# A change to a kernel

A Trainium2 kernel in Tile for eight cores. Each change is traced through the code before it is run; then its result is given, and at the end why.

## The inputs

From the reference program:

~~~python
D_MODEL = 1024
BATCH = 1
SEQ = 512
DEPTH = 1
MLA_HEADS = 8
MLA_Q_LORA = 256
MLA_KV_LORA = 256
MLA_NOPE = 64
MLA_ROPE = 32
MLA_V = 64
ROPE_THETA = 10000.0
DIL_PAIRS = ((128, 1), (512, 4), (2048, 16))
DIL_GROUPS = 3
DIL_HEADS_PER_GROUP = 4
DIL_HEAD_DIM = 128
DIL_HEADS = DIL_GROUPS * DIL_HEADS_PER_GROUP
MEM_LEN = 256
MEM_HEADS = 4
MEM_HEAD_DIM = 128
D_FF = 2816
N_BRANCHES = 3
Q_BLOCK = 128
EPS = 1e-5
ALPHA = (2 * DEPTH) ** 0.25
BETA = (8 * DEPTH) ** -0.25
MLA_OUT = MLA_HEADS * MLA_V
DIL_OUT = DIL_HEADS_PER_GROUP * DIL_HEAD_DIM
DIL_QKV = 3 * DIL_HEADS * DIL_HEAD_DIM
MEM_OUT = MEM_HEADS * MEM_HEAD_DIM
GATE_COLS = N_BRANCHES * D_MODEL
IN_SPLITS = (MLA_Q_LORA, MLA_KV_LORA, MLA_ROPE, DIL_QKV, MEM_OUT, GATE_COLS)
IN_COLS = MLA_Q_LORA + MLA_KV_LORA + MLA_ROPE + DIL_QKV + MEM_OUT + GATE_COLS
kernel_name = "hybrid_gated_mla_dilated_mem_encoder"
_first_inputs = setup_float32
_narrow_inputs = setup_float32
~~~

The reference program's inputs, by name, type and shape, before any split over the cores:

~~~text
x: bfloat16 [1, 512, 1024]
mem: bfloat16 [1, 256, 1024]
w_in: bfloat16 [1, 1024, 8736]
mla_q_norm: bfloat16 [1, 256]
mla_kv_norm: bfloat16 [1, 256]
w_uq: bfloat16 [1, 256, 768]
w_ukv: bfloat16 [1, 256, 1024]
w_mem_kv: bfloat16 [1, 1024, 1024]
w_br_mla: bfloat16 [1, 512, 1024]
w_br_dil: bfloat16 [1, 512, 1024]
w_br_mem: bfloat16 [1, 512, 1024]
w_o: bfloat16 [1, 1024, 1024]
ffn1_w_gate: bfloat16 [1, 1024, 2816]
ffn1_w_up: bfloat16 [1, 1024, 2816]
ffn1_w_down: bfloat16 [1, 2816, 1024]
ffn2_w_gate: bfloat16 [1, 1024, 2816]
ffn2_w_up: bfloat16 [1, 1024, 2816]
ffn2_w_down: bfloat16 [1, 2816, 1024]
ln1_g: bfloat16 [1, 1024]
ln1_b: bfloat16 [1, 1024]
ln2_g: bfloat16 [1, 1024]
ln2_b: bfloat16 [1, 1024]
ln3_g: bfloat16 [1, 1024]
ln3_b: bfloat16 [1, 1024]
~~~

## The kernel

This version passes the check below. Parts that the changes do not touch are left out, as marked.

~~~python
import contextlib
import numpy as np
import ml_dtypes
import concourse.bass as bass
from concourse import mybir
BF = mybir.dt.bfloat16
F32 = mybir.dt.float32
I32 = mybir.dt.int32
AF = mybir.ActivationFunctionType
OP = mybir.AluOpType
AX = mybir.AxisListType
GROUPS = [list(range(8))]
ALPHA = 2.0 ** 0.25
# ... lines 14 to 59 left out
def kernel(tc, ins, outs):
    nc = tc.nc
    V, S, G, PE, SP = nc.vector, nc.scalar, nc.gpsimd, nc.tensor, nc.sync
# ... lines 63 to 74 left out
    with contextlib.ExitStack() as es:
        W = es.enter_context(tc.sbuf_pool(name="wts", bufs=1))
        A = es.enter_context(tc.sbuf_pool(name="acts", bufs=1))
        T = es.enter_context(tc.sbuf_pool(name="tmp", bufs=2))
        P = es.enter_context(tc.psum_pool(name="ps", bufs=1))
        es.enter_context(tc.manual_schedule())
        def mmp(shape=(128, 512), dt=F32, name="mm"):
            return P.tile(list(shape), dt, name=name, tag="mm", bufs=4)
        def accp(shape=(128, 512), dt=F32, name="acc"):
            return P.tile(list(shape), dt, name=name, tag="acc", bufs=2)
        def tpp(shape=(128, 1024), dt=BF, name="tp"):
            return P.tile(list(shape), dt, name=name, tag="tp", bufs=1)
        def stp(shape=(128, 512), dt=F32, name="st"):
            return P.tile(list(shape), dt, name=name, tag="st", bufs=1)
        def mm(o, lhsT, rhs, start, stop, **k):
            return PE.matmul(o, lhsT=lhsT, rhs=rhs, start=start, stop=stop, **k)
        def evac(eng, o, i, scale=None):
            if eng == "V":
                if scale is None:
                    return V.tensor_copy(o, i)
                return V.tensor_scalar(out=o, in0=i, scalar1=scale, scalar2=None, op0=OP.mult)
            if scale is None:
                return S.copy(o, i)
            return S.activation(o, i, AF.Copy, scale=scale)
        wsrc = W.tile([128, 512], BF, name="wsrc")
        V.memset(wsrc[:], 1.0)
        epst = W.tile([128, 1], F32, name="epst")
        V.memset(epst[:], EPS)
        def preload(func):
            d = T.tile([128, 1], F32, name="preload")
            S.activation(d[:], epst[:], func)
        def warm(n, cols=512):
            ps = mmp(name="warm")
            for i in range(n):
                mm(ps[:, :cols], wsrc[:, 0:128], wsrc[:, :cols], True, True)
        hold = []
        def load(o, i, **k):
            d = SP.dma_start(out=o, in_=i, **k)
            while hold:
                tc.add_manual_dep(d.ins, hold.pop().ins.name, SYNC)
            return d
        kp = "(k p) f -> p k f"
        x_nat = W.tile([128, 4, 1024], BF, name="x_nat", tag="xw")
        xv = ins["x"][0].rearrange("(t p) d -> p t d", p=128)
        wg1 = W.tile([128, 8, 352], BF, name="wg1", tag="wg")
# ... lines 120 to 127 stand in the diff
        load(x_nat[:, 2:4, :], xv[:, 2:4, :])
        pid = SP.partition_id()
        head = pid // 2
        half = pid % 2
        pid_v = V.partition_id()
        half_v = pid_v % 2
        srcs_v = (pid_v // 2) % 2
        def load_down(i):
            wd = W.tile([128, 3, 1024], BF, name=f"wd{i}", tag="wd")
            src = ins[f"ffn{i}_w_down"][0]
            load(wd[:, 0:2, :], src[0:256, :].rearrange("(m p) d -> p m d", p=128))
            load(wd[0:96, 2, :], src[256:352, :])
            return wd
        wd1 = load_down(1)
        load(cst[:, 1:4, :], consts_d[:, 1:4, :])
        xo_nat = A.tile([64, 1024], BF, name="xo_nat")
        load(xo_nat[:], ins["x"][0].rearrange("(j r) d -> r j d", r=8)[bass.ds(pid, 1), :, :])
        eyea = W.tile([128, 128], F32, name="eyea")
        load(eyea[:], eyea_d[:])
        lnt = W.tile([128, 6, 8], BF, name="lnt")
        ln_nat = W.tile([48, 128], BF, name="ln_nat")
        for i in range(3):
            for k, nm in enumerate("gb"):
                load(ln_nat[16 * i + 8 * k:16 * i + 8 * k + 8, :], ins[f"ln{i + 1}_{nm}"][0].rearrange("(k p) -> k p", k=8))
        win = ins["w_in"][0].rearrange("(k p) c -> p k c", k=8)
        wdil = W.tile([128, 8, 9, 128], BF, name="wdil", tag="dw")
        dilv = win[:, :, 544:5152].rearrange("p k (g h c) -> p k g h c", g=9, h=4)
# ... lines 155 to 167 stand in the diff
        g_all = A.tile([128, 8, 3, 2, 32], BF, name="g_all")
        m_in = A.tile([128, 8, 64], BF, name="m_in")
# ... lines 170 to 179 stand in the diff
            inc = cc.remote_dma_broadcast_einops(o, i, remote_sem=sem, **kw)
            cc.wait_inc(sem, inc, acquire=[o if acquire is None else acquire])
        xT = W.tile([128, 8, 2, 8, 32], BF, name="xT", tag="xtw")
        def transpose_x(t):
            for h in range(2):
                tp = P.tile([128, 4, 16, 8], BF, name="tpx", tag="mm", bufs=4)
                for d in range(4):
# ... lines 187 to 198 stand in the diff
                        for dt in range(d0, d0 + 4):
# ... lines 200 to 208 stand in the diff
                k = 128 if m < 2 else 96
                ps = f.ps[m]
# ... lines 211 to 255 stand in the diff
                V.tensor_tensor(out=t1[:], in0=f.y, in1=bc(mu), op=OP.subtract)
                V.tensor_tensor(out=t1[:], in0=t1[:], in1=gb(0), op=OP.mult)
                V.reciprocal(rstd[:], rstd[:])
                V.tensor_tensor(out=t1[:], in0=t1[:], in1=bc(rstd[:]), op=OP.mult)
                r = V.tensor_tensor(out=outv, in0=t1[:], in1=gb(1), op=OP.add)
                f.t1, f.b = t1, gb(1)
# ... lines 262 to 274 stand in the diff
        transpose_x(2)
        transpose_x(3)
        rsA = fA.down("VSVS")
        tp = tpp((128, 8, 64))
        for dt in range(8):
            PE.transpose(tp[:, dt, :], xo_nat[:, 128 * dt:128 * dt + 128], ident[0:64, 0:64])
        V.tensor_copy(xoT[:], tp[:])
# ... lines 282 to 309 stand in the diff
        load(wc[:, 4:8, 0:544], win[:, 4:8, 0:544])
        cng = W.tile([128, 4], BF, name="cng")
        load(cng[:, 0:2], ins["mla_q_norm"][0].rearrange("(k p) -> p k", p=128), allow_slow_non_contiguous=True)
        load(cng[:, 2:4], ins["mla_kv_norm"][0].rearrange("(k p) -> p k", p=128), allow_slow_non_contiguous=True)
        kcs = W.tile([128, 64], F32, name="kcs")
# ... lines 315 to 323 stand in the diff
        v0 = A.tile([128, 4, 128], BF, name="v0")
        v12 = A.tile([128, 2, 2, 128], BF, name="v12")
        def select(hf):
            hv = h1all[:, hf].rearrange("p (u s b) d j -> p u s b d j", u=2, s=2)
            for u in range(2):
                V.tensor_copy(h1sel[:, :, :, hf, u, :], hv[:, u, bass.ds(half_v, 1), :, :, :].rearrange("p s b d j -> p (s b) d j"))
        def proj_kv0(hf, eng):
            pk = mmp((128, 2, 256))
            for k in range(2):
                for dt in range(8):
                    mm(pk[:, k, :], wdil[:, dt, 3 + 3 * k, :], h1all[:, hf, :, dt, :], dt == 0, dt == 7)
            evac(eng, kv0T[:, :, hf, :], pk[:])
        def proj_q(hf, pq, q):
            for dt in range(8):
                mm(pq[:, q, :], wdil[:, dt, q, :] if q < 3 else wmq[:, dt, :], h1sel[:, :, dt, hf].rearrange("p b u j -> p b (u j)"), dt == 0, dt == 7)
        def evac_q(hf, pq, eng):
            evac(eng, qT[:, :, :, hf].rearrange("p q b u j -> p q b (u j)"), pq[:].rearrange("p q (b f) -> p q b f", b=2), scale=128.0 ** -0.5)
        def proj_k(hf, eng):
            pk = mmp((128, 2, 128))
            for g in range(2):
                for dt in range(8):
                    mm(pk[:, g, :], wdil[:, dt, 4 + g, :], h1sel[:, :, dt, hf].rearrange("p b u j -> p b (u j)"), dt == 0, dt == 7)
            evac(eng, kT[:, :, :, hf].rearrange("p q b u j -> p q b (u j)"), pk[:].rearrange("p q (b f) -> p q b f", b=2))
        def proj_gate(hf, b):
            pg = mmp((128, 8, 32))
            for dt in range(8):
                mm(pg[:], wgt[:, dt, 128 * b:128 * b + 128], h1all[:, hf, :, dt, :], dt == 0, dt == 7)
# ... lines 351 to 357 stand in the diff
        proj_q(0, pq, 1)
        lnB.stats()
        h1B = lnB.finish(h1own[:, 1])
        proj_q(0, pq, 2)
        proj_q(0, pq, 3)
# ... lines 363 to 369 stand in the diff
        pc = stp((128, 5, 64))
        for t in range(5):
            k = 128 if t < 4 else 64
            o = pc[:, t, :] if t < 4 else pc[64:128, t, :]
            for dt in range(8):
                mm(o, wc[:, dt, 128 * t:128 * t + k], h1own[:, :, dt, :], dt == 0, dt == 7)
        c32 = A.tile([128, 4, 64], F32, name="c32")
        csq = A.tile([128, 4, 64], BF, name="csq")
        S.activation(csq[:], pc[:, 0:4, :], AF.Square)
        kt = A.tile([128, 64], F32, name="kt")
        V.tensor_tensor(out=kt[64:128, :], in0=pc[64:128, 4, :], in1=kcs[64:128, :], op=OP.mult)
        V.tensor_tensor(out=c32[:], in0=pc[:, 0:4, :], in1=cng[:].unsqueeze(2).to_broadcast([128, 4, 64]), op=OP.mult)
        ga = [proj_gate(0, 0)]
        pst = stp((128, 3, 64))
        for q in range(2):
            for t in range(2):
                mm(pst[:, q, :], ones_c, csq[:, 2 * q + t, :], t == 0, t == 1)
        mm(pst[64:128, 2, :], lm[64:128, :], kt[64:128, :], True, True)
        crs = A.tile([128, 128], F32, name="crs")
        S.activation(crs[:].rearrange("p (q j) -> p q j", q=2), pst[:, 0:2, :], AF.Sqrt, bias=epst[:])
        S.copy(c_own[64:128, 4, :], pst[64:128, 2, :])
        V.reciprocal(crs[:], crs[:])
        for q in range(2):
            cd = V.tensor_tensor(out=c_own[:, 2 * q:2 * q + 2, :], in0=c32[:, 2 * q:2 * q + 2, :],
                                 in1=crs[:, 64 * q:64 * q + 64].unsqueeze(1).to_broadcast([128, 2, 64]), op=OP.mult)
        xchg(c_all[:], c_own[:], repeat="R p t j -> S p R t j")
        hold.append(h1B)
        wuq = W.tile([128, 2, 128], BF, name="wuq")
        load(wuq[:, :, 0:96], ins["w_uq"][0].rearrange("(k p) c -> p k c", p=128))
        wukv = W.tile([128, 2, 128], BF, name="wukv")
# ... lines 400 to 423 stand in the diff
            g()
        select(1)
        proj_kv0(1, "S")
        pq = mmp((128, 4, 128))
        for q in range(4):
            proj_q(1, pq, q)
        evac_q(1, pq, "V")
        proj_k(1, "V")
        tp = tpp((128, 4, 128))
        for k in range(4):
            PE.transpose(tp[:, k, :], kv0T[:, 1, k // 2, 128 * (k % 2):128 * (k % 2) + 128], ident)
        evac("V", v0[:], tp[:])
        G.tensor_copy(wuq[:, :, 96:112], wuq[:, :, 80:96])
        G.tensor_copy(wuq[:, :, 112:128], wuq[:, :, 64:80])
        qx = A.tile([128, 512], F32, name="qx")
        kx = A.tile([128, 512], F32, name="kx")
        vx = A.tile([128, 4, 2, 64], BF, name="vx")
        ps = mmp()
        for k in range(2):
            mm(ps[:], wuq[:, k, :], c_all[:, :, k, :], k == 0, k == 1)
        V.tensor_tensor(out=qx[:], in0=ps[:], in1=tqs[:], op=OP.mult)
        ps = mmp()
        for k in range(2):
            mm(ps[0:64, :], wukv[:, k, 0:64], c_all[:, :, 2 + k, :], k == 0, k == 1)
        S.copy(kx[0:64, :], ps[0:64, :])
        V.tensor_copy(kx[64:128, :].rearrange("p (r j) -> p r j", r=8), c_all[64:128, :, 4, :])
        ps = mmp((128, 4, 64))
        for t in range(4):
            for e in range(2):
                for k in range(2):
                    mm(ps[64 * e:64 * e + 64, t, :], c_all[:, 2 * t + e, 2 + k, :], wukv[:, k, 64:128], k == 0, k == 1)
        V.tensor_copy(vx[:, :, 0, :], ps[:])
        S.copy(vx[:, :, 1, :], ps[:])
# ... lines 457 to 463 stand in the diff
            def s1(f):
                f.ps = mmp()
                mm(f.ps[:], qx[:, 128 * f.t:128 * f.t + 128], kx[:], True, True)
            def s2(f):
                nm = T.tile([128, 1], F32, name="nm")
                V.tensor_reduce(out=nm[:], in_=f.ps[:], axis=AX.X, op=OP.max, negate=True)
                f.pr = T.tile([128, 512], BF, name="pr", bufs=3)
                f.den = T.tile([128, 1], F32, name="den", bufs=3)
                S.activation(f.pr[:], f.ps[:], AF.Exp, bias=nm[:], accum_out=f.den[:])
            def s4(f):
                rd = T.tile([128, 1], F32, name="rd")
                V.reciprocal(rd[:], f.den[:])
                V.tensor_scalar(out=f.pr[:], in0=f.pr[:], scalar1=rd[:], scalar2=None, op0=OP.mult)
            def s5(f):
                tp = tpx((128, 4, 128))
                for k in range(4):
                    PE.transpose(tp[:, k, :], f.pr[:, 128 * k:128 * k + 128], ident)
                f.pT = T.tile([128, 4, 128], BF, name="pT")
                evac("S", f.pT[:], tp[:])
            def s7(f):
# ... lines 484 to 491 stand in the diff
                f.b = b
            def s1(f):
                b = f.b
                f.ps0, f.ps1 = mmp(), mmp()
                q = lambda g: qT[:, g, b].rearrange("p h u j -> p (h u j)")
                mm(f.ps0[:], q(0), kv0T[:, 0].rearrange("p h f -> p (h f)"), True, True)
                for g in range(2):
                    mm(f.ps1[:, 128 * g:128 * g + 128], q(1 + g), kT[:, g, b].rearrange("p h u j -> p (h u j)"), True, True)
                mm(f.ps1[:, 256:512], q(3), kmT[:], True, True)
            def s2(f):
                b = f.b
                sb = T.tile([128, 768], F32, name="sb", bufs=1)
                mx = T.tile([128, 4], F32, name="mx")
                nx = T.tile([128, 2], F32, name="nx")
                V.tensor_tensor_reduce(out=sb[:, 0:512], in0=f.ps0[:], in1=bias[:, b, 0:512], scale=1.0, scalar=-3.0e38, op0=OP.add, op1=OP.max, accum_out=mx[:, 0:1])
                V.tensor_tensor_reduce(out=sb[:, 512:768], in0=f.ps1[:, 0:256], in1=bias[:, b, 512:768], scale=1.0, scalar=mx[:, 0:1], op0=OP.add, op1=OP.max, accum_out=mx[:, 1:2])
                V.tensor_reduce(out=nx[:, 1:2], in_=f.ps1[:, 256:512], axis=AX.X, op=OP.max, negate=True)
                V.tensor_scalar(out=nx[:, 0:1], in0=mx[:, 1:2], scalar1=-1.0, scalar2=None, op0=OP.mult)
                f.pr = T.tile([128, 1024], BF, name="prd")
                f.den = T.tile([128, 2], F32, name="dend")
                S.activation(f.pr[:, 0:768], sb[:], AF.Exp, bias=nx[:, 0:1], accum_out=f.den[:, 0:1])
                S.activation(f.pr[:, 768:1024], f.ps1[:, 256:512], AF.Exp, bias=nx[:, 1:2], accum_out=f.den[:, 1:2])
            def s4(f):
                rd = T.tile([128, 2], F32, name="rdd")
                V.reciprocal(rd[:], f.den[:])
                V.tensor_scalar(out=f.pr[:, 0:768], in0=f.pr[:, 0:768], scalar1=rd[:, 0:1], scalar2=None, op0=OP.mult)
                V.tensor_scalar(out=f.pr[:, 768:1024], in0=f.pr[:, 768:1024], scalar1=rd[:, 1:2], scalar2=None, op0=OP.mult)
            def s5(f):
                tp = tpx((128, 8, 128))
                for k in range(8):
                    PE.transpose(tp[:, k, :], f.pr[:, 128 * k:128 * k + 128], ident)
                f.pT = T.tile([128, 8, 128], BF, name="pTd")
                evac("V", f.pT[:], tp[:])
            def s7(f):
                b = f.b
                po = accp((128, 2, 2, 2, 32))
                for k in range(6):
                    mm(po[:, 0], v0[:, k, :] if k < 4 else v12[:, b, k - 4, :], f.pT[:, k, :], k == 0, k == 5)
                for k in range(2):
                    mm(po[:, 1], vm[:, k, :], f.pT[:, 6 + k, :], k == 0, k == 1)
                av = a_in[:].rearrange("p (u s b) (x j) -> p u s b x j", u=2, s=2, x=4)
                for s in range(2):
# ... lines 534 to 543 stand in the diff
                for dt in range(8):
                    mm(pv[:].rearrange("p g c -> p (g c)"), h1sel[:, b, dt].rearrange("p h u j -> p (h u j)"), wdil[:, dt, 7:9, :], dt == 0, dt == 7)
                evac("V", v12[:, b], pv[:])
# ... lines 547 to 558 stand in the diff
                mm(ps[:, 0:256], wmem[:, dt, 0, :], memT[:, dt, :], dt == 0, dt == 7)
            for mt in range(2):
                for dt in range(8):
                    mm(ps[:, 256 + 128 * mt:384 + 128 * mt], memT[:, dt, 128 * mt:128 * mt + 128], wmem[:, dt, 1, :], dt == 0, dt == 7)
            evac("V", kmT[:], ps[:, 0:256])
            evac("S", vm[:], ps[:, 256:512].rearrange("p (m c) -> p m c", m=2))
        tpi = [0]
        def tpx(shape):
# ... lines 567 to 573 stand in the diff
                if i < n:
                    its[i].s1()
                    its[i].s2()
                if 0 <= i - lags[0] < n:
                    its[i - lags[0]].s4()
                if i in fills:
                    fills[i]()
                if 0 <= i - lags[1] < n:
# ... lines 582 to 589 stand in the diff
        load(wg2[:], ins["ffn2_w_gate"][0].rearrange(kp, k=8))
# ... lines 591 to 690 stand in the diff
~~~

## The check

Each version is built for the chip and then run in the instruction-level simulator with its race detector on. The run must end, and the outputs must be finite and agree with the reference within bounds. A version can fail by a data race, a semaphore race, a deadlock, NaN or inf, wrong values, a read of memory that it has not written, or a refusal by the build. The simulator fills memory that was never written with NaN and refuses most reads of bytes that still belong to an earlier tile. Tile gives a tile its slot at its first write; tiles of one tag take their slots in the order in which the code first writes them, while other ready work may be reordered; a deadlock over slots is found when the kernel is built.

## Change 1, to the kernel above

~~~diff
--- before.py
+++ after.py
@@ -120,8 +120,9 @@
         wu1 = W.tile([128, 8, 352], BF, name="wu1", tag="wu")
         cst = W.tile([128, 4, 128], BF, name="cst")
         ident, ident4, ones_d, ones_c = (cst[:, i, :] for i in range(4))
-        load(x_nat[:, 0:2, :], xv[:, 0:2, :])
         load(cst[:, 0, :], consts_d[:, 0, :])
+        load(x_nat[:, 0, :], xv[:, 0, :])
+        load(x_nat[:, 1, :], xv[:, 1, :])
         for k in range(2):
             load(wg1[:, 4 * k:4 * k + 4, :], ins["ffn1_w_gate"][0].rearrange(kp, k=8)[:, 4 * k:4 * k + 4, :])
         load(wu1[:], ins["ffn1_w_up"][0].rearrange(kp, k=8))
@@ -155,13 +156,17 @@
         def load_dil(*gs):
             for g in gs:
                 load(wdil[:, :, g, :], dilv[:, :, g, bass.ds(head, 1), :])
-        load_dil(3, 6)
+        load_dil(3, 6, 0)
         rs_in = [A.tile([128, 8, 8, 32], BF, name=f"rsin{h}") for h in range(2)]
         rs_out = [A.tile([128, 8, 8, 32], BF, name=f"rsout{h}") for h in range(2)]
         h1own = A.tile([128, 2, 8, 32], BF, name="h1own")
         h1all = A.tile([128, 2, 8, 8, 32], BF, name="h1all")
-        h2own = A.tile([128, 2, 8, 32], BF, name="h2own")
-        h2all = h1all
+        CH = ((0, 16), (16, 48), (48, 64))
+        h2own = [A.tile([128, 8, b - a], BF, name=f"h2own{a}") for a, b in CH]
+        h1flat = h1all[:].rearrange("p h r d j -> p (h r d j)")
+        h2all = [h1flat[:, 64 * a:64 * b].rearrange("p (r d j) -> p r d j", r=8, d=8) for a, b in CH]
+        rin2 = [rs_in[i][:].rearrange("p s d j -> p (s d j)")[:, 0:64 * (b - a)].rearrange("p (s d j) -> p s d j", s=8, d=8) for i, (a, b) in zip((0, 1, 0), CH)]
+        rout2 = [rs_out[i][:].rearrange("p s d j -> p (s d j)")[:, 0:64 * (b - a)].rearrange("p (s d j) -> p s d j", s=8, d=8) for i, (a, b) in zip((0, 1, 0), CH)]
         c_own = A.tile([128, 5, 64], BF, name="c_own")
         c_all = A.tile([128, 8, 5, 64], BF, name="c_all")
         g_in = A.tile([128, 8, 3, 2, 32], BF, name="g_in")
@@ -170,10 +175,13 @@
         m_all = A.tile([128, 8, 64], BF, name="m_all")
         a_in = A.tile([128, 8, 128], BF, name="a_in")
         a_all = A.tile([128, 8, 128], BF, name="a_all")
-        f_in = [A.tile([128, 256], BF, name=f"f_in{h}") for h in range(2)]
-        f_all = [h1all[:, h].rearrange("p r d j -> p r (d j)") for h in range(2)]
+        f_in = [A.tile([4 * (b - a), 256], BF, name=f"f_in{a}") for a, b in CH]
+        f_all = [c_all[0:64].rearrange("p r t j -> p (r t j)")[:, 0:2048].rearrange("p (r f) -> p r f", r=8),
+                 h1flat[:, 0:2048].rearrange("p (r f) -> p r f", r=8),
+                 h1flat[0:64, 2048:4096].rearrange("p (r f) -> p r f", r=8)]
+        opad = A.tile([128, 8, 112], BF, name="opad")
         shared = [t[:] for t in rs_out] + [h1all[:], c_all[:], g_all[:], m_all[:], a_all[:]]
-        cc = es.enter_context(tc.collective(replica_groups=GROUPS, shared_outs=shared, sems=14))
+        cc = es.enter_context(tc.collective(replica_groups=GROUPS, shared_outs=shared, sems=17))
         sems = list(cc.sems)
         def xchg(o, i, acquire=None, **kw):
             sem = sems.pop(0)
@@ -187,12 +195,12 @@
                     PE.transpose(tp[:, d], x_nat[:, t, 128 * (4 * h + d):128 * (4 * h + d) + 128], ident)
                 evac("VS"[h], xT[:, 4 * h:4 * h + 4, t // 2, :, 16 * (t % 2):16 * (t % 2) + 16].rearrange("p d r j -> p d j r"), tp[:])
         class Ffn:
-            def __init__(f, i, hf, rhs, wg, wu, wd):
-                f.i, f.hf, f.rhs, f.w, f.wd = i, hf, rhs, (wg, wu), wd
-                f.hT = T.tile([128, 3, 256], BF, name="hT")
-                f.ps, f.vv = [], []
+            def __init__(f, n, rhs, wg, wu, wd, rin, rout):
+                f.n, f.rhs, f.w, f.wd, f.rin, f.rout = n, rhs, (wg, wu), wd, rin, rout
+                f.hT = T.tile([128, 3, 8 * n], BF, name="hT")
+                f.vv = []
             def gates(f):
-                f.ps = [mmp((128, 2, 256)) for _ in range(3)]
+                f.ps = [mmp((128, 2, 8 * f.n)) for _ in range(3)]
                 for d0 in (0, 4):
                     for m in range(3):
                         k = 128 if m < 2 else 96
@@ -200,9 +208,9 @@
                             mm(f.ps[m][:k, 0, :], f.w[0][:, dt, 128 * m:128 * m + k], f.rhs(dt), dt == 0, dt == 7)
                 for m in range(3):
                     k = 128 if m < 2 else 96
-                    th = T.tile([128, 256], F32, name="th")
+                    th = T.tile([128, 8 * f.n], F32, name="th")
                     S.activation(th[:k], f.ps[m][:k, 0, :], AF.Tanh, scale=0.5)
-                    vv = T.tile([128, 256], F32, name="vv", bufs=3)
+                    vv = T.tile([128, 8 * f.n], F32, name="vv", bufs=3)
                     V.scalar_tensor_tensor(out=vv[:k], in0=th[:k], scalar=1.0, in1=f.ps[m][:k, 0, :], op0=OP.add, op1=OP.mult)
                     f.vv.append(vv)
             def up(f, m):
@@ -211,45 +219,55 @@
                 for dt in range(8):
                     mm(ps[:k, 1, :], f.w[1][:, dt, 128 * m:128 * m + k], f.rhs(dt), dt == 0, dt == 7)
                 V.tensor_tensor(out=f.hT[:k, m, :], in0=f.vv[m][:k], in1=ps[:k, 1, :], op=OP.mult)
-            def down(f, engs="SVSV"):
-                dst = rs_in[f.hf]
-                for d2 in range(4):
-                    ps = mmp((128, 2, 8, 32))
-                    for d in range(2):
+            def down(f, engs):
+                per = 2 if f.n == 32 else 4
+                for i, e in enumerate(engs):
+                    ps = mmp((128, per, 8, f.n))
+                    for d in range(per):
                         for m in range(3):
                             k = 128 if m < 2 else 96
-                            mm(ps[:, d, :, :], f.wd[:k, m, 128 * (2 * d2 + d):128 * (2 * d2 + d) + 128], f.hT[:k, m, :], m == 0, m == 2)
-                    last = evac(engs[d2], dst[:, :, 2 * d2:2 * d2 + 2, :], ps[:].rearrange("p d r j -> p r d j"))
-                xchg(rs_out[f.hf][:], dst[:], rearrange="R p S d j -> S p R d j")
+                            c = 128 * (per * i + d)
+                            mm(ps[:, d, :, :], f.wd[:k, m, c:c + 128], f.hT[:k, m, :], m == 0, m == 2)
+                    last = evac(e, f.rin[:, :, per * i:per * i + per, :], ps[:].rearrange("p d r j -> p r d j"))
+                xchg(f.rout, f.rin, rearrange="R p S d j -> S p R d j")
                 return last
-        def rs_start(res):
-            acc = accp((128, 8, 32))
+        def rs_start(res, n=32, tag="acc"):
+            acc = P.tile([128, 8, n], F32, name="acc", tag=tag, bufs=2 if tag == "acc" else 1)
             mm(acc[:], eyea[:], res, True, False)
             return acc
-        def rs_sum(acc, hf):
+        def rs_sum(acc, rout, start=False):
             for r in range(8):
-                mm(acc[:], ident4, rs_out[hf][:, r, :, :], False, r == 7)
+                mm(acc[:], ident4, rout[:, r], start and r == 0, r == 7)
+        def rs_tree(rout, res, n):
+            t4 = T.tile([128, 4, 8, n], F32, name="t4", tag="sb", bufs=1)
+            V.tensor_tensor(out=t4[:], in0=rout[:, 0:4], in1=rout[:, 4:8], op=OP.add)
+            V.tensor_tensor(out=t4[:, 0:2], in0=t4[:, 0:2], in1=t4[:, 2:4], op=OP.add)
+            V.tensor_tensor(out=t4[:, 0], in0=t4[:, 0], in1=t4[:, 1], op=OP.add)
+            V.scalar_tensor_tensor(out=t4[:, 0], in0=t4[:, 0], scalar=0.25 / ALPHA, in1=res, op0=OP.mult, op1=OP.add)
+            y = T.tile([128, 8, n], F32, name="yt", bufs=1)
+            V.tensor_scalar(out=y[:], in0=t4[:, 0], scalar1=ALPHA, scalar2=None, op0=OP.mult)
+            return y
         class Ln:
-            def __init__(f, idx, y):
-                f.idx, f.y = idx, y
-                f.ysq = T.tile([128, 8, 32], BF, name="ysq")
-                f.ybf = T.tile([128, 8, 32], BF, name="ybf")
+            def __init__(f, idx, y, n=32):
+                f.idx, f.y, f.n = idx, y, n
+                f.ysq = T.tile([128, 8, n], BF, name="ysq")
+                f.ybf = T.tile([128, 8, n], BF, name="ybf")
                 V.tensor_copy(f.ybf[:], y)
                 S.activation(f.ysq[:], f.ybf[:], AF.Square)
             def stats(f):
-                f.st = stp((128, 2, 32))
+                f.st = stp((128, 2, f.n))
                 for k, src in enumerate((f.ybf, f.ysq)):
                     for dt in range(8):
                         mm(f.st[:, k, :], ones_d, src[:, dt, :], dt == 0, dt == 7)
             def finish(f, outv):
-                nm2 = T.tile([128, 32], F32, name="nm2")
-                rstd = T.tile([128, 32], F32, name="rstd")
-                mut = T.tile([128, 32], F32, name="mu")
+                nm2 = T.tile([128, f.n], F32, name="nm2")
+                rstd = T.tile([128, f.n], F32, name="rstd")
+                mut = T.tile([128, f.n], F32, name="mu")
                 mu = mut[:]
                 V.tensor_copy(mu, f.st[:, 0, :])
-                bc = lambda a: a.unsqueeze(1).to_broadcast([128, 8, 32])
-                gb = lambda k: lnt[:, 2 * f.idx + k, :].unsqueeze(2).to_broadcast([128, 8, 32])
-                t1 = T.tile([128, 8, 32], F32, name="ln_t1")
+                bc = lambda a: a.unsqueeze(1).to_broadcast([128, 8, f.n])
+                gb = lambda k: lnt[:, 2 * f.idx + k, :].unsqueeze(2).to_broadcast([128, 8, f.n])
+                t1 = T.tile([128, 8, f.n], F32, name="ln_t1")
                 V.scalar_tensor_tensor(out=nm2[:], in0=mu, scalar=-1.0, in1=mu, op0=OP.mult, op1=OP.mult)
                 V.tensor_tensor(out=nm2[:], in0=f.st[:, 1, :], in1=nm2[:], op=OP.add)
                 S.activation(rstd[:], nm2[:], AF.Sqrt, bias=epst[:])
@@ -262,13 +280,13 @@
                 return r
             def copy32(f, out32):
                 G.tensor_tensor(out=out32, in0=f.t1[:], in1=f.b, op=OP.add)
-        h1f = A.tile([128, 2, 8, 32], F32, name="h1f")
-        h2f = A.tile([128, 2, 8, 32], F32, name="h2f")
+        h1f = A.tile([128, 8, 64], F32, name="h1f")
+        h2f = [A.tile([128, 8, b - a], F32, name=f"h2f{a}") for a, b in CH]
         xoT = A.tile([128, 8, 64], F32, name="xoT")
         warm(8)
         transpose_x(0)
         transpose_x(1)
-        fA = Ffn(0, 0, lambda dt: xT[:, dt, 0], wg1, wu1, wd1)
+        fA = Ffn(32, lambda dt: xT[:, dt, 0], wg1, wu1, wd1, rs_in[0][:], rs_out[0][:])
         fA.gates()
         for m in range(3):
             fA.up(m)
@@ -282,28 +300,29 @@
         tp = tpp((128, 48))
         PE.transpose(tp[:], ln_nat[:], ident[0:48, 0:48])
         V.tensor_copy(lnt[:].rearrange("p a k -> p (a k)"), tp[:])
-        fB = Ffn(0, 1, lambda dt: xT[:, dt, 1], wg1, wu1, wd1)
+        fB = Ffn(32, lambda dt: xT[:, dt, 1], wg1, wu1, wd1, rs_in[1][:], rs_out[1][:])
         fB.gates()
         preload(AF.Sqrt)
-        accA = rs_start(xoT[:, :, 0:32])
-        rs_sum(accA, 0)
-        lnA = Ln(0, accA[:])
+        accA = accp((128, 8, 32))
+        rs_sum(accA, rs_out[0], True)
+        yA = T.tile([128, 8, 32], F32, name="yt", bufs=1)
+        V.scalar_tensor_tensor(out=yA[:], in0=xoT[:, :, 0:32], scalar=ALPHA, in1=accA[:], op0=OP.mult, op1=OP.add)
+        lnA = Ln(0, yA[:])
         fB.up(0)
         lnA.stats()
         h1A = lnA.finish(h1own[:, 0])
         xchg(h1all[:, 0], h1own[:, 0], repeat="R p d j -> S p R d j")
-        lnA.copy32(h1f[:, 0])
+        lnA.copy32(h1f[:, :, 0:32])
         fB.up(1)
         fB.up(2)
+        rsB = fB.down("SSSS")
         accB = rs_start(xoT[:, :, 32:64])
-        rsB = fB.down("SSSS")
         hold.append(rsA)
         wmq = W.tile([128, 8, 128], BF, name="wmq")
-        load_dil(0, 1, 2)
+        load_dil(1, 2)
         load(wmq[:], win[:, :, 5152:5664].rearrange("p k (h c) -> p k h c", h=4)[:, :, bass.ds(head, 1), :])
-        load_dil(4)
+        load_dil(4, 5)
         hold.append(h1A)
-        load_dil(5)
         wc = W.tile([128, 8, 576], BF, name="wc", tag="cw")
         load(wc[:, 0:4, 0:544], win[:, 0:4, 0:544])
         hold.append(rsB)
@@ -315,9 +334,11 @@
         load(kcs[64:128, :], kown_d[bass.ds(pid, 1), :, :])
         lm = W.tile([128, 64], F32, name="lm")
         load(lm[64:128, :], lmat_d[64:128, :])
+        mem_nat = A.tile([128, 2, 1024], BF, name="mem_nat")
+        load(mem_nat[:], ins["mem"][0].rearrange("(m p) d -> p m d", p=128))
         wgt = W.tile([128, 8, 384], BF, name="wgt")
         load(wgt[:], win[:, :, 5664:8736].rearrange("p k (r c) -> p k r c", r=8)[:, :, bass.ds(pid, 1), :])
-        h1sel = A.tile([128, 2, 8, 2, 2, 32], BF, name="h1sel")
+        h1sel = A.tile([128, 2, 8, 2, 2, 32], BF, name="h1sel", tag="hs")
         qT = A.tile([128, 4, 2, 2, 2, 32], BF, name="qT")
         kT = A.tile([128, 2, 2, 2, 2, 32], BF, name="kT")
         kv0T = A.tile([128, 2, 2, 256], BF, name="kv0T")
@@ -351,7 +372,7 @@
             return lambda: S.activation(g_in[:, :, b, hf, :], pg[:], AF.Tanh, scale=0.5)
         select(0)
         proj_kv0(0, "S")
-        rs_sum(accB, 1)
+        rs_sum(accB, rs_out[1])
         lnB = Ln(0, accB[:])
         pq = mmp((128, 4, 128))
         proj_q(0, pq, 0)
@@ -363,7 +384,14 @@
         evac_q(0, pq, "S")
         proj_k(0, "S")
         xchg(h1all[:, 1], h1own[:, 1], repeat="R p d j -> S p R d j")
-        lnB.copy32(h1f[:, 1])
+        lnB.copy32(h1f[:, :, 32:64])
+        memT = A.tile([128, 8, 256], BF, name="memT")
+        for mt in range(2):
+            for h in range(2):
+                tp = P.tile([128, 4, 128], BF, name="tpm", tag="mm", bufs=4)
+                for d in range(4):
+                    PE.transpose(tp[:, d, :], mem_nat[:, mt, 128 * (4 * h + d):128 * (4 * h + d) + 128], ident)
+                evac("S", memT[:, 4 * h:4 * h + 4, 128 * mt:128 * mt + 128], tp[:])
         G.tensor_copy(wc[:, :, 544:560], wc[:, :, 528:544])
         G.tensor_copy(wc[:, :, 560:576], wc[:, :, 512:528])
         G.memset(c_own[0:64, 4, :], 0.0)
@@ -400,24 +428,24 @@
         load(wukv[:], ins["w_ukv"][0].rearrange("(k p) c -> p k c", p=128))
         tqs = W.tile([128, 512], F32, name="tqs")
         load(tqs[:], tq_d[:])
+        load_dil(7)
         hold.append(cd)
-        load_dil(7, 8)
+        load_dil(8)
         slp = W.tile([128, 4], F32, name="slp")
         load(slp[:], slopes_d[bass.ds(pid, 1), :, :])
         dists = W.tile([128, 2, 768], BF, name="dists")
         load(dists[:], dist_d[bass.ds(half, 1), :, :, :])
-        mem_nat = A.tile([128, 2, 1024], BF, name="mem_nat")
-        load(mem_nat[:], ins["mem"][0].rearrange("(m p) d -> p m d", p=128))
         wmem = W.tile([128, 8, 2, 128], BF, name="wmem")
         memv = ins["w_mem_kv"][0].rearrange("(k p) (t h c) -> p k t h c", k=8, t=2, h=4)
         for t in range(2):
             load(wmem[:, :, t, :], memv[:, :, t, bass.ds(head, 1), :])
-        wbm = W.tile([128, 4, 1024], BF, name="wbm", tag="xw")
-        load(wbm[:], ins["w_br_mla"][0].rearrange("(h p) c -> p h c", p=128))
         wbd = [W.tile([128, 4, 1024], BF, name="wbdil", tag="xtw"), W.tile([128, 4, 1024], BF, name="wbmem", tag="cw")]
         load(wbd[0][:], ins["w_br_dil"][0].rearrange("(h p) c -> p h c", p=128))
         load(wbd[1][:], ins["w_br_mem"][0].rearrange("(h p) c -> p h c", p=128))
+        wbm = W.tile([128, 4, 1024], BF, name="wbm", tag="xw")
+        load(wbm[:], ins["w_br_mla"][0].rearrange("(h p) c -> p h c", p=128))
         wo = W.tile([128, 8, 1024], BF, name="wo", tag="dw")
+        wov = ins["w_o"][0].rearrange("(k p) c -> p k c", p=128)
         ga += [proj_gate(0, 1), proj_gate(0, 2)]
         preload(AF.Tanh)
         for g in ga:
@@ -457,7 +485,6 @@
         kmT = A.tile([128, 256], BF, name="kmT")
         vm = A.tile([128, 2, 128], BF, name="vm")
         bias = A.tile([128, 2, 768], F32, name="bias")
-        memT = A.tile([128, 8, 256], BF, name="memT")
         class Mla:
             def __init__(f, t):
                 f.t = t
@@ -484,8 +511,9 @@
                 po = accp((128, 128))
                 for k in range(4):
                     mm(po[:], vx[:, k].rearrange("p e c -> p (e c)"), f.pT[:, k, :], k == 0, k == 3)
-                V.tensor_scalar(out=m_in[:, 2 * f.t:2 * f.t + 2, :], in0=po[:].rearrange("p (r j) -> p r j", r=2), scalar1=slp[:, 3:4], scalar2=None, op0=OP.mult)
+                r = V.tensor_scalar(out=m_in[:, 2 * f.t:2 * f.t + 2, :], in0=po[:].rearrange("p (r j) -> p r j", r=2), scalar1=slp[:, 3:4], scalar2=None, op0=OP.mult)
                 if f.t == 3:
+                    f.last = r
                     xchg(m_all[:], m_in[:], rearrange="R p S j -> S p R j")
         class Dil:
             def __init__(f, b):
@@ -534,10 +562,10 @@
                     f.last = evac("VS"[s], av[:, :, s, b, :, :], po[:].rearrange("p x h u j -> p u (x h) j"), scale=0.5)
                 if b == 1:
                     xchg(a_all[:], a_in[:], rearrange="R p S f -> S p R f")
-        def fill_gates():
-            for b in range(3):
-                proj_gate(1, b)()
-            xchg(g_all[:].rearrange("p r b h j -> p r (b h j)"), g_in[:].rearrange("p s b h j -> p s (b h j)"), rearrange="R p S f -> S p R f", acquire=g_all[:])
+        def fill_gate(b):
+            proj_gate(1, b)()
+            if b == 2:
+                xchg(g_all[:].rearrange("p r b h j -> p r (b h j)"), g_in[:].rearrange("p s b h j -> p s (b h j)"), rearrange="R p S f -> S p R f", acquire=g_all[:])
         def fill_v12():
             for b in range(2):
                 pv = mmp((128, 2, 128))
@@ -547,12 +575,6 @@
         def fill_bias():
             for g, (lo, hi) in enumerate(((0, 512), (512, 640), (640, 768))):
                 S.activation(bias[:, :, lo:hi], dists[:, :, lo:hi], AF.Copy, scale=slp[:, g:g + 1])
-        def fill_mem_t():
-            for mt in range(2):
-                tp = tpx((128, 1024))
-                for dt in range(8):
-                    PE.transpose(tp[:, 128 * dt:128 * dt + 128], mem_nat[:, mt, 128 * dt:128 * dt + 128], ident)
-                evac("VS"[mt], memT[:, :, 128 * mt:128 * mt + 128], tp[:].rearrange("p (d t) -> p d t", d=8))
         def fill_mem_kv():
             ps = mmp()
             for dt in range(8):
@@ -567,7 +589,7 @@
             tpi[0] += 1
             return P.tile(list(shape), BF, name="tpa", tag=("tp", "st")[tpi[0] % 2], bufs=1)
         fill_bias()
-        items = [Mla(t) for t in range(4)] + [Dil(b) for b in range(2)]
+        items = [Mla(0), Mla(1), Dil(0), Dil(1), Mla(2), Mla(3)]
         def pipe(its, fills, lags=(1, 2, 3)):
             n = len(its)
             for i in range(n + lags[2]):
@@ -582,8 +604,10 @@
                     its[i - lags[1]].s5()
                 if 0 <= i - lags[2] < n:
                     its[i - lags[2]].s7()
-        pipe(items, {0: fill_v12, 1: fill_mem_t, 3: fill_mem_kv, 5: fill_gates})
-        load(wo[:], ins["w_o"][0].rearrange("(k p) c -> p k c", p=128))
+        pipe(items, {0: fill_v12, 1: fill_mem_kv, 3: lambda: fill_gate(0), 4: lambda: fill_gate(1), 5: lambda: fill_gate(2)})
+        load(wo[:, 0:4, :], wov[:, 0:4, :])
+        hold.append(items[3].last)
+        load(wo[:, 4:8, :], wov[:, 4:8, :])
         hold.append(items[-1].last)
         wg2 = W.tile([128, 8, 352], BF, name="wg2", tag="wg")
         wu2 = W.tile([128, 8, 352], BF, name="wu2", tag="wu")
@@ -591,100 +615,100 @@
         load(wu2[:], ins["ffn2_w_up"][0].rearrange(kp, k=8))
         wd2 = load_down(2)
         preload(AF.Sqrt)
+        gv = g_all[:].rearrange("p r k h j -> p (r k) (h j)").rearrange("p (b c) j -> p c b j", b=3)
+        gy = A.tile([128, 2, 8, 64], F32, name="gy", tag="hs")
+        mrg = A.tile([128, 8, 64], BF, name="mrg")
+        def branch(w, src):
+            ps = mmp((128, 8, 64))
+            for c in range(8):
+                for h in range(4):
+                    mm(ps[:, c, :], w[:, h, 128 * c:128 * c + 128], src[:, h], h == 0, h == 3)
+            return ps
+        def gated(o, x, ps, a, b):
+            V.scalar_tensor_tensor(out=o, in0=gv[:, :, x, a:b], scalar=1.0, in1=ps[:, :, a:b], op0=OP.add, op1=OP.mult)
+        acc2 = [rs_start(h1f[:, :, a:b], b - a, t) for (a, b), t in zip(CH, ("acc", "acc", "tp"))]
+        asel = A.tile([128, 4, 2, 64], BF, name="asel")
+        V.tensor_copy(asel[:].rearrange("p h x j -> p h (x j)"),
+                      a_all[:].rearrange("p (h s) f -> p h s f", s=2)[:, :, bass.ds(srcs_v, 1), :].rearrange("p h s f -> p h (s f)"))
+        for x in range(2):
+            gated(gy[:, x], 1 + x, branch(wbd[x], asel[:, :, x]), 0, 64)
+        G.tensor_tensor(out=gy[:, 0], in0=gy[:, 0], in1=gy[:, 1], op=OP.add)
         msel = A.tile([128, 4, 64], BF, name="msel")
         mv = m_all[:].rearrange("p (h e) j -> p h e j", e=2)
         V.tensor_tensor(out=msel[:], in0=mv[:, :, 0, :], in1=mv[:, :, 1, :], op=OP.add)
-        asel = A.tile([128, 4, 2, 64], BF, name="asel")
-        mrg = A.tile([128, 2, 8, 32], BF, name="mrg")
-        gv = g_all[:].rearrange("p r k h j -> p (r k) h j").rearrange("p (b c) h j -> p c b h j", b=3)
-        gyt = [T.tile([128, 3, 8, 32], F32, name="gy") for _ in range(2)]
-        bps = {}
-        def branch(hf, x, fin=True):
-            ts = slice(32 * hf, 32 * hf + 32)
-            ps = bps[hf, x] = mmp((128, 8, 32))
-            for c in range(8):
-                ct = slice(128 * c, 128 * c + 128)
-                for h in range(4):
-                    lhsT, rhs = (wbm[:, h, ct], msel[:, h, ts]) if x == 0 else (wbd[x - 1][:, h, ct], asel[:, h, x - 1, ts])
-                    mm(ps[:, c, :], lhsT, rhs, h == 0, h == 3)
-            if fin:
-                branch_v(hf, x)
-        def branch_v(hf, x):
-            gy = gyt[hf]
-            V.scalar_tensor_tensor(out=gy[:, x], in0=gv[:, :, x, hf, :], scalar=1.0, in1=bps[hf, x][:], op0=OP.add, op1=OP.mult)
-            if x == 1:
-                V.tensor_tensor(out=gy[:, 0], in0=gy[:, 0], in1=gy[:, 1], op=OP.add)
-            if x == 2:
-                V.tensor_tensor(out=mrg[:, hf], in0=gy[:, 0], in1=gy[:, 2], op=OP.add)
-        def w_out(hf, acc):
+        pm = branch(wbm, msel)
+        for a, b in ((0, 16), (16, 64)):
+            gated(gy[:, 1, :, a:b], 0, pm, a, b)
+            V.tensor_tensor(out=mrg[:, :, a:b], in0=gy[:, 0, :, a:b], in1=gy[:, 1, :, a:b], op=OP.add)
+        def w_out(c):
+            a, b = CH[c]
             for dt in range(8):
                 for ct in range(8):
-                    mm(acc[:, dt, :], wo[:, ct, 128 * dt:128 * dt + 128], mrg[:, hf, ct, :], False, dt == 7 and ct == 7)
-        acc2 = [rs_start(h1f[:, h]) for h in range(2)]
-        branch(0, 0)
-        branch(1, 0)
-        warm(5)
-        V.tensor_copy(asel[:].rearrange("p h x j -> p h (x j)"),
-                      a_all[:].rearrange("p (h s) f -> p h s f", s=2)[:, :, bass.ds(srcs_v, 1), :].rearrange("p h s f -> p h (s f)"))
-        branch(0, 1)
-        branch(0, 2)
-        branch(1, 1, False)
-        branch(1, 2, False)
-        yb = T.tile([128, 2, 8, 32], F32, name="yb", tag="sb", bufs=1)
-        for x in (1, 2):
-            S.copy(yb[:, x - 1], bps[1, x][:])
-        for x in (1, 2):
-            g1 = T.tile([128, 8, 32], F32, name="g1", bufs=1)
-            G.tensor_scalar(out=g1[:], in0=gv[:, :, x, 1, :], scalar1=1.0, scalar2=None, op0=OP.add)
-            G.tensor_tensor(out=g1[:], in0=g1[:], in1=yb[:, x - 1], op=OP.mult)
-            G.tensor_tensor(out=(gyt[1][:, 0] if x == 1 else mrg[:, 1]), in0=g1[:], in1=gyt[1][:, 0], op=OP.add)
-        w_out(0, acc2[0])
-        l2A = Ln(1, acc2[0][:])
-        l2A.stats()
-        l2A.finish(h2own[:, 0])
-        xchg(h2all[:, 0], h2own[:, 0], repeat="R p d j -> S p R d j")
-        w_out(1, acc2[1])
-        l2B = Ln(1, acc2[1][:])
-        warm(3)
-        l2B.stats()
-        warm(6)
-        l2B.finish(h2own[:, 1])
-        xchg(h2all[:, 1], h2own[:, 1], repeat="R p d j -> S p R d j")
-        l2A.copy32(h2f[:, 0])
-        l2B.copy32(h2f[:, 1])
+                    mm(acc2[c][:, dt, :], wo[:, ct, 128 * dt:128 * dt + 128], mrg[:, ct, a:b], False, dt == 7 and ct == 7)
+            return Ln(1, acc2[c][:], b - a)
+        def send2(c):
+            l2[c].finish(h2own[c][:])
+            xchg(h2all[c], h2own[c][:], repeat="R p d j -> S p R d j")
+        l2 = [w_out(0)]
+        warm(2)
+        l2[0].stats()
+        l2.append(w_out(1))
+        send2(0)
+        l2[1].stats()
+        l2.append(w_out(2))
+        send2(1)
         preload(AF.Tanh)
-        def store(hf, o):
-            tp = tpp((128, 2, 128))
-            for dt in range(8):
-                PE.transpose(tp[16 * dt // 32 * 32:16 * dt // 32 * 32 + 32, dt % 2, :], o[:, dt, :], ident)
-            V.tensor_copy(f_in[hf][:], tp[:].rearrange("p a b -> p (a b)"))
-            xchg(f_all[hf], f_in[hf][:], repeat="R t f -> S t R f")
-            ov = out[0].rearrange("(h j r) (q d) -> h q j r d", h=2, r=8, q=4)
+        G.memset(opad[:], 0.0)
+        l2[0].copy32(h2f[0][:])
+        l2[1].copy32(h2f[1][:])
+        l2[2].stats()
+        F = [Ffn(b - a, lambda dt, c=c: h2all[c][:, :, dt, :], wg2, wu2, wd2, rin2[c], rout2[c]) for c, (a, b) in enumerate(CH)]
+        def store(c, o):
+            a, b = CH[c]
+            n = b - a
+            if n == 32:
+                tp = tpp((128, 2, 128))
+                for dt in range(8):
+                    q = dt // 2
+                    PE.transpose(tp[32 * q:32 * q + 32, dt % 2, :], o[:, dt, :], ident)
+            else:
+                tp = tpp((64, 2, 128), F32)
+                for e in range(2):
+                    for q in range(4):
+                        mm(tp[:, e, :], opad[:, 2 * q + e, 48 - 16 * q:112 - 16 * q], ident, q == 0, q == 3)
+            V.tensor_copy(f_in[c][:], tp[:].rearrange("p a b -> p (a b)"))
+            xchg(f_all[c], f_in[c][:], repeat="R t f -> S t R f")
+            ov = out[0].rearrange("(j r) (q d) -> q j r d", r=8, q=4)
             for q in range(4):
-                (SP, (SP, S)[hf])[q % 2].dma_start(out=ov[hf, q], in_=f_all[hf][32 * q:32 * q + 32])
-        o3 = [A.tile([128, 8, 32], BF, name=f"o3{h}") for h in range(2)]
-        fA = Ffn(1, 0, lambda dt: h2all[:, 0, :, dt, :], wg2, wu2, wd2)
-        fB = Ffn(1, 1, lambda dt: h2all[:, 1, :, dt, :], wg2, wu2, wd2)
-        fA.gates()
+                (SP, (SP, S)[c == 2])[q % 2].dma_start(out=ov[q, a:b], in_=f_all[c][n * q:n * q + n])
+        def norm3(c, y):
+            n = CH[c][1] - CH[c][0]
+            f = Ln(2, y, n)
+            f.stats()
+            o = opad[:, :, 48:64] if n == 16 else T.tile([128, 8, 32], BF, name="o3")[:]
+            f.finish(o)
+            return o
+        F[0].gates()
         for m in range(3):
-            fA.up(m)
-        fA.down("VSVS")
-        fB.gates()
+            F[0].up(m)
+        send2(2)
+        l2[2].copy32(h2f[2][:])
+        F[0].down("VS")
+        F[1].gates()
+        for m in range(3):
+            F[1].up(m)
+        F[1].down("VSVS")
+        F[2].gates()
         preload(AF.Sqrt)
-        acc = rs_start(h2f[:, 0])
-        rs_sum(acc, 0)
-        l3A = Ln(2, acc[:])
-        fB.up(0)
-        l3A.stats()
-        l3A.finish(o3[0][:])
-        fB.up(1)
-        fB.up(2)
-        acc = rs_start(h2f[:, 1])
-        fB.down("SVSV")
-        store(0, o3[0])
-        warm(8, 256)
-        rs_sum(acc, 1)
-        l3B = Ln(2, acc[:])
-        l3B.stats()
-        l3B.finish(o3[1][:])
-        store(1, o3[1])
+        y = rs_tree(rout2[0], h2f[0][:], 16)
+        for m in range(3):
+            F[2].up(m)
+        o = norm3(0, y[:])
+        F[2].down("VS")
+        store(0, o)
+        y = rs_tree(rout2[1], h2f[1][:], 32)
+        store(1, norm3(1, y[:]))
+        acc = rs_start(h2f[2][:], 16)
+        warm(4, 256)
+        rs_sum(acc, rout2[2])
+        store(2, norm3(2, acc[:]))
~~~

### Trace

1. The diff, hunk by hunk.
- Loads: `x_nat` comes in as two single-block loads after `cst[:, 0, :]`. `load_dil` gets column group 0 earlier.
- Buffers: `CH = ((0,16),(16,48),(48,64))` cuts FFN2 into three chunks. `h2own`, `f_in`, `h2f`, `h2all`, `f_all`, `rin2`, `rout2` follow it. `opad` is new and `sems` becomes 17.
- `Ffn`, `Ln`, `rs_start` take a width, `rs_sum` takes the receive view and a start flag; `rs_tree` is new (tags `sb`, `yt`).
- FFN1 sums `accA` without its residual and adds that on Vector.
- `mem_nat` loads early; `memT` is built before the pipe through tag `mm`.
- The pipe runs Mla, Mla, Dil, Dil, Mla, Mla, with gates as three fills.
- The merge works on 64 columns. `gy` shares tag `hs` with `h1sel`, and `acc2[2]` sits in tag `tp`.
- Output: three stores, the 16-wide ones through padded matmuls.

2. Do 17 semaphores suffice? FFN1 down 2, h1 2, c 1, g/a/m 3, h2 3, FFN2 down 3, stores 3. The sum is 17, one `pop(0)` each.

3. Are the early loads safe against waits? `ident` reads only `cst[:, 0, :]`, still loaded. `proj_q(0, pq, 1)` needs group 1, loaded behind `rsA`. `proj_gate(0, 0)` needs `wgt`, loaded before the `h1B` hold. `load_dil(7)` now precedes the `cd` hold. `memT` needs `mem_nat`, queued behind `rsB`, which is produced by earlier PE work. No SP wait points at something that needs a later SP load.

4. Chunk geometry. `h1flat` has 2*8*8*32 = 4096 elements. `h2all` takes 0:1024, 1024:3072, 3072:4096: disjoint, 64n elements each. `rin2` views are 1024, 2048, 1024 of 2048. `f_all[0]` takes 2048 of the 2560 in `c_all`.

5. `Ffn` at n=16: gate tiles are [128,2,128] F32, 1 KiB. `down` has per = 4, so a tile is 4*8*16 = 512 F32, exactly one bank; "VS" covers i=0 (d 0..3) and i=1 (d 4..7). At n=32, per = 2 and four letters cover eight blocks. Three `hT` tiles are called with two buffers, but slots go at first write: `F[2].up(0)` comes after `F[0].down`, so the first slot has its last reader emitted already. The three `vv` slots are consumed by the ups before the next `gates`.

6. PSUM in the merge. `acc2` holds both `acc` slots and the single `tp` slot. The last `tp` reader in the pipe is emitted before. The next `tp` writer is `store(0)`, after `send2(2)` has read `acc2[2]` in `finish`. `st` has one slot: `stats` 0, `send2(0)`, `stats` 1, `send2(1)`, `stats` 2, `send2(2)`; each reader comes before the next writer. In each `acc2`, the `rs_start` matmul covers all 8n columns with `start`; the later matmuls pass False, so they add, as the Trainium skill's PSUM page states for set bits.

7. `branch` fills [128,8,64] F32, one bank. A new c clears the bank's bits, but each earlier c is complete, and bits, not data, are cleared. `gated` has one PSUM input on Vector; the GpSimd add of `gy` touches SBUF only. `gy` is 2*8*64*4 = 4096 bytes, as is `h1sel`, whose last reader is `fill_v12` at trip 0. The `gv` index 128*(3r+k) = 1024b+128c holds.

8. The pipe, n=6, trips 0..8. `fill_mem_kv` at trip 1 writes `kmT` before `Dil(0).s1` at trip 2. `v12` is written at trip 0 and read at trip 5. `Dil(1).s7` is at trip 6 and `Mla(3).s7` at trip 8; `items[3].last` and `items[-1].last` are both set (`f.t == 3`). Two `prd` buffers serve two Dil items.

9. `Ln` slots: `ln_t1` has two. `copy32` for chunks 0 and 1 is emitted before `send2(2)` writes a third. `yt` has one: `norm3(0)` finishes before `rs_tree(rout2[1])`.

10. Values. `rs_tree` gives ALPHA*(res + 0.25/ALPHA*sum). This agrees with `ident4` and `eyea` if these are 0.25 and ALPHA times identity; their tables are left out, but `yA` adds ALPHA*`xoT` to `rs_sum`, consistent with it. The accumulations are F32.

11. Padded store. Window `48-16*q:112-16*q` is 64 wide; q=0 is 48:112, q=3 is 0:64, so columns 48:64 land on rows 16q..16q+15. The zeros come from `G.memset(opad[:], 0.0)`, emitted before `finish`. Four matmuls sum into [64,128], and e=1 clears bits only after e=0 is complete. `ov[q, a:b]` is [n,8,256], matching `f_all[c][n*q:n*q+n]`.

12. Peers writing shared buffers. `f_all[1]` covers `h2all` 0 and half of 1: a peer sends it only after receiving `rout2[1]` from every core, so every core has read both. `f_all[2]` likewise follows `rout2[2]`.

13. `rout2[2]` and `rout2[0]` are the same bytes of `rs_out[0]`. Core A sends `F[2].down` after its own `norm3(0)`. Does it thereby know that core B has run `rs_tree(rout2[0], ...)`? What A has received proves only B's `F[0].down` and `send2(2)`, perhaps `F[1].down`; all precede B's `rs_tree`. So data flow alone does not order this pair. The remaining order would have to come from the collective: `rs_out` is named in `shared_outs`, and collectives give ready signals that peers wait for. B's destination is acquired by an exchange written after `rs_tree`. If the signal covers that, the write waits. How `remote_dma_broadcast_einops` places it is not in the printed lines, so this stays the open risk rather than a shown fault. Locally, `rs_in[0]` is rewritten only after the first send has read it, which Tile tracks.

14. Space: removed are `gyt` 6 KiB and `g1` 1 KiB; added are `opad` 1792 bytes, `yt` 1 KiB, 1 KiB in `sb` and 512 bytes in `f_in`. The net falls.

15. Weighing. Slots, shapes, sums and holds close. The riskiest new access is the remote write of `rout2[2]` over `rout2[0]`, closed only by the ready signal behind `shared_outs=shared`; a data race would be the failure if that signal does not cover it. The forecast is a pass with that reservation.

Verdict before the run: it passes the check (chance of passing: 64 in 100).

### Result

The version failed with a data race.

~~~text
concourse.bass_interp.WorkerRaceCondition: Worker process crashed during simulation: 1 (exit code 1), 2 (exit code 1), 3 (exit code 1), 5 (exit code 1), 6 (exit code 1), 7 (exit code 1), 8 (exit code 1)
Worker 1 raised bass_rust.RaceCondition: Multi-core race on rsout0_149: prior op issued by core 3, current op issued by core 3 (detected on core 0)
WRITE(rsout0_149) without proper synchronization with prior op WRITE(rsout0_149) that updates collective_11_88 to 4, but this WRITE only waited on collective_11_88 >= 0.
Prior Instruction I-1700 :  PL RemoteDMABroadcastHostgenTriggerAnt wait:S[Activation_88]>=71 out=[dt.bfloat16@rsout0_149_set:[[2048, 128], [1, 1024]]] in=[dt.bfloat16@rsin0_147_set:[[2048, 128], [1, 1024]]] contiguous_bytes=256 remote_sem=112 remote_sem_name=collective_11_88 local_sem_update=SyncUpdate(sync_type='semaphore', id=118, ant_name='DMAHOSTGEN0_88', update_mode='sem-add-imm', update_value=16, update_reg=None) src_stride_d=256 src_stride_i=262144 src_stride_j=0 dst_stride_s=256 dst_stride_i=262144 dst_stride_j=0 dim_i=128 dim_j=1 dst_shared=False cce=0 cce_dtype=0 replica_group_size=8 [cut]
Current Instruction I-1939 :  PL RemoteDMABroadcastHostgenTriggerAnt wait:S[Activation_88]>=83 out=[dt.bfloat16@rsout0_149_set:[[2048, 128], [1, 1024]]] in=[dt.bfloat16@rsin0_147_set:[[2048, 128], [1, 1024]]] contiguous_bytes=256 remote_sem=114 remote_sem_name=collective_13_88 local_sem_update=SyncUpdate(sync_type='semaphore', id=131, ant_name='DMAHOSTGEN2_88', update_mode='sem-add-imm', update_value=16, update_reg=None) src_stride_d=256 src_stride_i=262144 src_stride_j=0 dst_stride_s=256 dst_stride_i=262144 dst_stride_j=0 dim_i=128 dim_j=1 dst_shared=False cce=0 cce_dtype=0 replica_group_size [cut]
Prior Instruction Traceback:
File "kernel.py", line 696, in kernel
F[0].down("VS")
File "kernel.py", line 232, in down
xchg(f.rout, f.rin, rearrange="R p S d j -> S p R d j")
File "kernel.py"
~~~

## Trying a fix

Step 13's open risk: core 3's collective_13 write (I-1939, F[2].down) covers the elements of rsout0 that core 3 wrote under collective_11 (I-1700, F[0].down) on core 0, with nothing ordering them. The repair gives `rout2[2]` the idle upper half of `rs_out[0]`, needing no extra signal.

~~~diff
--- before.py
+++ after.py
@@ -167,5 +167,5 @@
         h2all = [h1flat[:, 64 * a:64 * b].rearrange("p (r d j) -> p r d j", r=8, d=8) for a, b in CH]
         rin2 = [rs_in[i][:].rearrange("p s d j -> p (s d j)")[:, 0:64 * (b - a)].rearrange("p (s d j) -> p s d j", s=8, d=8) for i, (a, b) in zip((0, 1, 0), CH)]
-        rout2 = [rs_out[i][:].rearrange("p s d j -> p (s d j)")[:, 0:64 * (b - a)].rearrange("p (s d j) -> p s d j", s=8, d=8) for i, (a, b) in zip((0, 1, 0), CH)]
+        rout2 = [rs_out[i][:].rearrange("p s d j -> p (s d j)")[:, o:o + 64 * (b - a)].rearrange("p (s d j) -> p s d j", s=8, d=8) for i, o, (a, b) in zip((0, 1, 0), (0, 0, 1024), CH)]
         c_own = A.tile([128, 5, 64], BF, name="c_own")
         c_all = A.tile([128, 8, 5, 64], BF, name="c_all")
~~~

The two receive ranges become 0:1024 and 1024:2048 of the 2048 elements, so no FFN2 write meets another. The upper half was last used in FFN1, whose reads precede the h1 exchange on every core. No space or semaphore is added, and `rin2` keeps its locally tracked reuse. The remaining risk is a fault in the padded stores or the three output exchanges, which the race hid; steps 11 and 12 speak against one. Chance of passing: 84 in 100.

The patched version passed the check.

The run confirms that with `rout2[2]` at elements 1024:2048 the race is gone and that the outputs agree with the reference; the patched version was not run on a chip. The patch cures the overlap itself and adds no ordering. It gives up nothing of the change: three chunks, 17 semaphores and the shared `rs_in[0]` range stay.

## Why change 1 failed

`wait_inc` executes nothing by default. It orders the receiving core's later accesses to `acquire` and holds no peer's push. A second push onto the same bytes is ordered only by news, received by its sender, that the receiver has waited for the first. `store(0, o)` could carry that news, but it is written after `F[2].down("VS")`, and nothing makes that push wait for it.

Before the change, FFN2 pushed once into `rs_out[0]` and once into `rs_out[1]`. Between their FFN1 use and that reuse stood exchanges that each core sent after its `rs_sum` reads.

On a chip, no harm is shown by the message for the reported pair of writes, but core 0's `rs_tree` read of `rout2[0]` is not ordered before core 3's second write either.

The trace in hindsight. Step 13 reached the right bytes and then let them go. It found that "data flow alone does not order this pair". It then allowed, under an "if", that "B's destination is acquired by an exchange written after `rs_tree`" could hold the sender.

`cc.wait_inc(sem, inc, acquire=...)` names buffers for this core's later accesses and makes no peer's push wait. The trace also looked only at B's read against A's second write, and not at A's two writes to B, which is the pair reported.

Step 15 therefore set a pass above a fault for which it had no closing line.

To carry over. When two pushes of a collective are given the same destination bytes, look for an exchange, or a chain of them, that starts at each receiver after it has waited for the first and finished its reads of those bytes, and that the sender has received before it issues the second. Without one, give the two pushes disjoint bytes. A `wait_inc` with `acquire` on the receiver does not supply that order.
